# A change to a kernel

A Trainium2 kernel in Tile. Each change is traced through the code before it is run; then its result is given, and at the end why.

## The inputs

From the reference program:

~~~python
D_MODEL = 1024
BATCH = 1
SEQ = 2048
DEPTH = 1
GRID_W = 64
HEAD_DIM = 64
NA_HEADS = D_MODEL // 256
NA_WIDTH = NA_HEADS * HEAD_DIM
NA_KR_MAX = 8
NA_KC = 16
MLA_HEADS = D_MODEL // 128
MLA_NOPE = 64
MLA_ROPE = 32
MLA_V = 64
MLA_Q_RANK = 384
MLA_KV_RANK = 256
MLA_WIDTH = MLA_HEADS * MLA_V
ROPE_THETA = 10000.0
Q_BLOCK = 128
CONV_WIDTH = D_MODEL // 4
CONV_K = 3
D_MIX = NA_WIDTH + MLA_WIDTH + CONV_WIDTH
D_IN = 3 * NA_WIDTH + MLA_Q_RANK + MLA_KV_RANK + MLA_ROPE + 3 * CONV_WIDTH
OUT_GROUPS = D_MIX // HEAD_DIM
D_FF = -(-8 * D_MODEL // (3 * 256)) * 256
EPS = 1e-6
kernel_name = 'hybrid_na_mla_shortconv_encoder'
_drawn_inputs = setup_inputs
def setup_inputs(seed: int = 0) -> dict:
    key = jax.random.key(seed)
    ks = jax.random.split(key, 24)
    f32 = jnp.float32
    def dense(k, shape, fan_in, mult=1.0):
        return jax.random.normal(k, shape, f32) * (mult * fan_in ** -0.5)
    def gain(k, shape):
        return 1.0 + 0.05 * jax.random.normal(k, shape, f32)
    def small(k, shape, s):
        return s * jax.random.normal(k, shape, f32)
    L = DEPTH
    return {
        'x': jax.random.normal(ks[0], (BATCH, SEQ, D_MODEL), f32),
        'c': jax.random.normal(ks[1], (BATCH, D_MODEL), f32),
        'positions': jnp.broadcast_to(jnp.arange(SEQ, dtype=jnp.int32), (BATCH, SEQ)),
        'norm1_g': gain(ks[2], (L, D_MODEL)),
        'norm2_g': gain(ks[3], (L, D_MODEL)),
        'w_ada': dense(ks[4], (L, D_MODEL, 6 * D_MODEL), D_MODEL, 0.5),
        'b_ada': small(ks[5], (L, 6 * D_MODEL), 0.02),
        'w_in': dense(ks[6], (L, D_MODEL, D_IN), D_MODEL),
        'na_q_g': gain(ks[7], (L, HEAD_DIM)),
        'na_k_g': gain(ks[8], (L, HEAD_DIM)),
        'na_rpb': small(ks[9], (L, NA_HEADS, 2 * NA_KR_MAX - 1, 2 * NA_KC - 1), 0.05),
        'mla_q_a_g': gain(ks[10], (L, MLA_Q_RANK)),
        'mla_kv_a_g': gain(ks[11], (L, MLA_KV_RANK)),
        'mla_w_uq': dense(ks[12], (L, MLA_Q_RANK, MLA_HEADS * (MLA_NOPE + MLA_ROPE)), MLA_Q_RANK),
        'mla_w_ukv': dense(ks[13], (L, MLA_KV_RANK, MLA_HEADS * (MLA_NOPE + MLA_V)), MLA_KV_RANK),
        'mla_qn_g': gain(ks[14], (L, MLA_NOPE)),
        'mla_kn_g': gain(ks[15], (L, MLA_NOPE)),
        'mla_qr_g': gain(ks[16], (L, MLA_ROPE)),
        'mla_kr_g': gain(ks[17], (L, MLA_ROPE)),
        'conv_w': dense(ks[18], (L, CONV_K, CONV_WIDTH), CONV_K),
        'conv_b': small(ks[19], (L, CONV_WIDTH), 0.02),
        'out_norm_g': gain(ks[20], (L, D_MIX)),
        'w_out': dense(ks[21], (L, D_MIX, D_MODEL), D_MIX),
        'w_gu': dense(ks[22], (L, D_MODEL, 2 * D_FF), D_MODEL),
        'w_down': dense(ks[23], (L, D_FF, D_MODEL), D_FF),
    }
def setup_inputs(seed=0):
    import zlib
    import numpy as np
    out = dict(_drawn_inputs(seed))
    spreads = {}
    factors = {'norm1_g': 3.715,
     'norm2_g': 4.034,
     'na_q_g': 8.0,
     'na_k_g': 8.0,
     'na_rpb': 8.0,
     'mla_q_a_g': 8.0,
     'mla_kv_a_g': 5.076,
     'mla_qn_g': 8.0,
     'mla_kn_g': 8.0,
     'mla_qr_g': 8.0,
     'mla_kr_g': 8.0,
     'conv_b': 64.0,
     'out_norm_g': 4.079}
    for name, (base, spread) in spreads.items():
        noise = np.random.default_rng([zlib.crc32(name.encode()), seed]).standard_normal(out[name].shape)
        drawn = base * np.exp(spread * noise) if base else spread * noise
        out[name] = __import__('jax').numpy.asarray(drawn.astype(out[name].dtype))
    for name, factor in factors.items():
        out[name] = (out[name] * factor).astype(out[name].dtype)
    return out
~~~

## The kernel

This version passes the check below. Parts that the changes do not touch are left out, as marked.

~~~python
import math
from collections import deque
from contextlib import ExitStack
from functools import partial
import numpy as np
import concourse.bass as bass
import concourse.tile as tile
from concourse import mybir
from concourse.masks import make_identity
from concourse._compat import with_exitstack
F32 = mybir.dt.float32
F32R = mybir.dt.float32r
BF16 = mybir.dt.bfloat16
I32 = mybir.dt.int32
AF = mybir.ActivationFunctionType
ALU = mybir.AluOpType
AX = mybir.AxisListType
ET = mybir.EngineType
PSUM = bass.MemoryType.PSUM
DRAM = bass.MemoryType.DRAM
P = 128
T = 2048
D = 1024
KD = D // P
CH = 512
NCH = T // CH
NTT = CH // P
HD = 64
NAH = 4
MH = 8
NOPE = 64
ROPE = 32
QKD = NOPE + ROPE
QR = 384
KVR = 256
FF = 2816
NFF = FF // P
EPS = 1e-6
GW = 64
NEG = -1.0e30
MAGIC = 12582912.0
C_BADA = 0
C_C = 48
C_N1 = 56
C_N2 = 64
C_ON = 72
C_CB = 80
C_CW = 82
C_QA = 88
C_KVA = 91
C_NQ = 93
C_NK = 94
C_QN = 95
C_KN = 96
NCOL = 97
RWIN = [(0, 11), (4, 15), (12, 15), (20, 12)]
CWIN = [(0, 24), (8, 32), (24, 32), (40, 24)]
RCAT = [0, 1, 1, 2]
CCAT = [0, 1, 1, 2]
BCOL = {}
# ... lines 61 to 66 left out
NBC = _o
@with_exitstack
def encoder_trunk(ctx: ExitStack, tc: tile.TileContext, x, cols, pos, inv, rg, ind, sel, b_ada, w_ada, w_adat, crow, w_in, w_conv3,
# ... lines 70 to 72 left out
    dma = nc.sync.dma_start
    const = ctx.enter_context(tc.tile_pool(name="const", bufs=1))
    dram = ctx.enter_context(tc.tile_pool(name="dram", bufs=1, space=DRAM))
    def scratch(shape, name):
        return dram.tile(shape, F32, name=name)
# ... lines 78 to 85 left out
    nqh, nql = scratch([NAH * HD, T], "nqh"), scratch([NAH * HD, T], "nql")
    nkhd, nkld = scratch([NAH * HD, T], "nkhd"), scratch([NAH * HD, T], "nkld")
    nvt = scratch([T, NAH * HD], "nvt")
    ident = const.tile([P, P], F32, name="ident")
    make_identity(nc, ident)
    mh = const.tile([P, 16], F32, name="mh")
    g.memset(mh, -0.5)
    ones_f = const.tile([P, P], F32, name="ones_f")
    g.memset(ones_f, 1.0)
    ones_r = const.tile([P, 2], F32R, name="ones_r")
    g.memset(ones_r.bitcast(F32), 1.0)
    colt = const.tile([P, NCOL], F32, name="colt")
    dma(colt, cols)
    a1 = const.tile([P, KD], F32, name="a1")
    b1 = const.tile([P, KD], F32, name="b1")
    a2 = const.tile([P, KD], F32, name="a2")
    b2 = const.tile([P, KD], F32, name="b2")
    g1b = const.tile([P, D], F32, name="g1b")
    g2b = const.tile([P, D], F32, name="g2b")
    gnq = const.tile([P, 1], F32, name="gnq")
    v.tensor_scalar(gnq, colt[:, C_NQ:C_NQ + 1], HD ** -0.5, None, ALU.mult)
    cact = const.tile([P, KD], F32, name="cact")
    s.activation(cact, colt[:, C_C:C_C + KD], AF.Silu)
    def rstd(dst, ssq, n, inv_n):
        g.tensor_scalar(dst, ssq, inv_n, EPS, ALU.mult, ALU.add)
        g.tensor_tensor(out=dst, in0=dst, in1=mh[:, 0:1].broadcast_to([P, n]), op=ALU.pow)
    with ExitStack() as c1:
        mk = lambda name, bufs, **kw: c1.enter_context(tc.tile_pool(name=name, bufs=bufs, reuse_waits="tile", **kw))
# ... lines 114 to 128 left out
        def bank_mm():
            return banks["mm"].tile([P, CH], F32, name="mm")
        def bank_tp():
            return banks["tp"].tile([P, CH], F32, name="tp")
        def rstd_n(dst, ssq, n, inv_n):
            t = small.tile([P, 32], F32, name="nt")
            u = small.tile([P, 32], F32, name="nu")
            v.tensor_scalar(t[:, :n], ssq, inv_n, EPS, ALU.mult, ALU.add)
            s.activation(u[:, :n], t[:, :n], AF.Sqrt)
            v.reciprocal(u[:, :n], u[:, :n])
            w = small.tile([P, 32], F32, name="nw")
            v.tensor_tensor(out=w[:, :n], in0=u[:, :n], in1=u[:, :n], op=ALU.mult)
            v.scalar_tensor_tensor(w[:, :n], w[:, :n], -0.5, t[:, :n], ALU.mult, ALU.mult)
            v.scalar_tensor_tensor(dst, w[:, :n], 1.5, u[:, :n], ALU.add, ALU.mult)
        def ada_load(i, f, e):
            wt = ada.tile([P, D], F32, name="wt")
            r0 = (2 * i + e) * D + f * P
            dma(wt, w_adat[r0:r0 + P])
            return wt
        def ada_cols(i, f, wt, e, a_, b_, gcol):
            su = small.tile([P, 1], F32, name="su")
            v.scalar_tensor_tensor(wt, wt, 1.0, cb, ALU.mult, ALU.mult, accum_out=su)
            b0 = C_BADA + (3 * i + e) * KD + f
            if e == 0:
                v.tensor_tensor(out=b_[:, f:f + 1], in0=su, in1=colt[:, b0:b0 + 1], op=ALU.add)
            else:
                v.scalar_tensor_tensor(a_[:, f:f + 1], su, 1.0, colt[:, b0:b0 + 1], ALU.add, ALU.add)
                v.tensor_tensor(out=a_[:, f:f + 1], in0=a_[:, f:f + 1], in1=colt[:, gcol + f:gcol + f + 1], op=ALU.mult)
        def ada_rows(dst, c0, j):
            js = slice(j * CH, (j + 1) * CH)
            st = {}
            def load(k0):
                if k0 == 0:
                    dma(dst[:, js], b_ada[:, c0 + j * CH:c0 + (j + 1) * CH].broadcast_to([P, CH]))
                    st["acc"] = adacc.tile([P, CH], F32, name="acc")
                acc = st["acc"]
                wt = ada.tile([P, 2, CH], F32, name="wt")
# ... lines 166 to 172 left out
            def put():
                ps = bank_tp()
                pe.matmul(ps, ones_f, st["acc"], start=True, stop=True)
                v.tensor_tensor(out=dst[:, js], in0=dst[:, js], in1=ps, op=ALU.add)
            return [partial(load, k0) for k0 in range(0, KD, 2)] + [lambda: None, lambda: None, put]
        NT = T // P
        qta = tabs.tile([P, NT, ROPE], F32, name="qta")
        qtb = tabs.tile([P, NT, ROPE], F32, name="qtb")
        kta = tabs.tile([P, NT, ROPE], F32, name="kta")
        ktb = tabs.tile([P, NT, ROPE], F32, name="ktb")
        def rope_tables():
            neg = tm.tile([1, T], F32, name="neg", tag="qk")
            g.memset(neg, -1.0)
            dma(krh[ROPE:ROPE + 1, :], neg)
            posi = small.tile([P, NT], I32, name="posi", bufs=1)
            dma(posi, pos)
            posf = small.tile([P, NT], F32, name="posf", bufs=1)
            v.tensor_copy(posf, posi)
            invt = small.tile([P, 16], F32, name="invt", bufs=1)
            dma(invt, inv.broadcast_to([P, 16]))
            rgt = tm.tile([P, 2 * ROPE], F32, name="rgt", tag="qrr")
            dma(rgt, rg.broadcast_to([P, 2 * ROPE]))
            ang = tm.tile([P, NT, 16], F32, name="ang", tag="qn")
            v.tensor_tensor(out=ang, in0=posf[:, :, None].broadcast_to([P, NT, 16]),
                            in1=invt[:, None, :].broadcast_to([P, NT, 16]), op=ALU.mult)
            rn = tm.tile([P, NT, 16], F32, name="rn", tag="qrp")
# ... lines 199 to 207 left out
            sn = tm.tile([P, NT, 16], F32, name="sn", tag="qr2")
            cs = tm.tile([P, NT, 16], F32, name="cs", tag="kr2")
# ... lines 210 to 220 left out
        def split_w(raw, kk, n, eng=v):
            hi = wh.tile([P, 2, CH], F32R, name="whi")
            lo = wh.tile([P, 2, CH], F32R, name="wlo")
            s.activation(hi[:, :kk, :n], raw[:, :kk, :n], AF.Copy)
            eng.tensor_tensor(out=lo[:, :kk, :n], in0=raw[:, :kk, :n], in1=hi[:, :kk, :n].bitcast(F32),
                              op=ALU.subtract)
            return hi, lo
        def load_raw(parts):
            raw = wr.tile([P, 2, CH], F32, name="raw")
            for off, w, ap in parts:
                dma(raw[:, :ap.shape[0] // P, off:off + w], ap.rearrange("(k p) n -> p k n", p=P))
            return raw
        stream, loaded, split, taken = [], [], [], [0]
        def load_upto(n):
            while len(loaded) < min(n, len(stream)):
                loaded.append(load_raw(stream[len(loaded)][0]))
        def split_upto(n, eng=v):
            while len(split) < min(n, len(stream)):
                _, kk, w = stream[len(split)]
                split.append(split_w(loaded[len(split)], kk, w, eng))
        def weights_next():
            i = taken[0]
            taken[0] += 1
            load_upto(i + 5)
            split_upto(i + 3)
            return split[i]
        side, slow, ticks = deque(), deque(), [0]
        def tick():
            if side:
                side.popleft()()
            ticks[0] += 1
            if slow and ticks[0] % 2 == 0:
                slow.popleft()()
        def later(n):
            side.extend([lambda: None] * n)
        def tok_major(ps, hT, nk, n, k, hi, lo):
            first, last = k == 0, k == nk - 1
            th, tl = hT[k]
            def low(t):
                pe.matmul(ps[t][:, :n], tl[:, t * P:(t + 1) * P], hi, start=False, stop=last)
# ... lines 261 to 266 left out
            if not last:
                for t in range(NTT):
                    low(t)
        def steps(nk):
            ks = [0] + list(range(nk % 2 or 2, nk + 1, 2))
            return [(a, b - a) for a, b in zip(ks, ks[1:])]
        def proj(hT, nk, n, before=None):
            ps = [bank_mm() for _ in range(NTT)]
            for k0, kk in steps(nk):
                hi, lo = weights_next()
                for k in range(kk):
                    if before:
                        before(k0 + k)
                    tok_major(ps, hT, nk, n, k0 + k, hi[:, k, :n], lo[:, k, :n])
                    tick()
            return ps
        def transposes(src, w):
            tp = bank_tp()
            for t in range(NTT):
                pe.transpose(out=tp[:w, t * P:(t + 1) * P], in_=src(t), identity=ident)
            return tp
        def split_scaled(tp, hi, lo, gcol, w=P):
            s.activation(hi, tp, AF.Copy, scale=gcol)
            v.scalar_tensor_tensor(lo, tp, gcol, hi.bitcast(F32), ALU.mult, ALU.subtract)
        def cols_of(w, c0, n):
            return lambda k0, kk: [(0, n, w[k0 * P:(k0 + kk) * P, c0:c0 + n])]
        def load_x(c, t, xt):
            xx = xp.tile([P, D], F32, name="xx")
            dma(xx, x[c * CH + t * P:c * CH + (t + 1) * P, :])
            xt.append(xx)
        def stats_x(xt):
            ssx = small.tile([P, NTT], F32, name="ssx")
            for t in range(NTT):
                junk = junkp.tile([P, D], BF16, name="junk", tag="sq", bufs=2)
                s.activation(junk, xt[t], AF.Square, accum_out=ssx[:, t:t + 1])
            rx = small.tile([P, NTT], F32, name="rx")
            rstd_n(rx, ssx, NTT, 1.0 / D)
            return rx
        def scale_x(xt, rx, c0=0, c1=D):
            for t in range(NTT):
                v.tensor_scalar(xt[t][:, c0:c1], xt[t][:, c0:c1], rx[:, t:t + 1], None, ALU.mult)
        def flip_x(xt, f):
            return transposes(lambda t: xt[t][:, f * P:(f + 1) * P], P)
        def modulate(tp, hT, f, eng):
            th = hp.tile([P, CH], F32R, name="hh")
            tl = hp.tile([P, CH], F32R, name="hl")
            s.activation(th, tp, AF.Identity, scale=a1[:, f:f + 1], bias=b1[:, f:f + 1])
            hf = junkp.tile([P, CH], F32, name="hf", bufs=2)
            v.tensor_scalar(hf, tp, a1[:, f:f + 1], b1[:, f:f + 1], ALU.mult, ALU.add)
            eng.tensor_tensor(out=tl, in0=hf, in1=th.bitcast(F32), op=ALU.subtract)
            hT.append((th, tl))
        def p_cq(c, ps):
            cq = tm.tile([P, NTT, QR], F32, name="cq")
            ss = small.tile([P, NTT], F32, name="ssq")
            for t in range(NTT):
                junk = junkp.tile([P, D], BF16, name="junk", tag="sq", bufs=2)
                v.tensor_copy(cq[:, t], ps[t][:, :QR])
                s.activation(junk[:, :QR], cq[:, t], AF.Square, accum_out=ss[:, t:t + 1])
            rs = small.tile([P, NTT], F32, name="rsq")
            rstd_n(rs, ss, NTT, 1.0 / QR)
            for t in range(NTT):
                v.tensor_scalar(cq[:, t], cq[:, t], rs[:, t:t + 1], None, ALU.mult)
            return cq
        def t_cq(c, cq, cqT):
            def flip(k):
                tp = transposes(lambda t: cq[:, t, k * P:(k + 1) * P], P)
                th = latq.tile([P, CH], F32R, name="cqh")
                tl = latq.tile([P, CH], F32R, name="cql")
                split_scaled(tp, th, tl, colt[:, C_QA + k:C_QA + k + 1])
                cqT.append((th, tl))
            side.extend(partial(flip, k) for k in range(QR // P))
        NKV = KVR + ROPE
        def p_ckv(c, hT):
            ps = proj(hT, KD, NKV)
            ckv = tm.tile([P, NTT, NKV], F32, name="ckv")
            ss = small.tile([P, 2 * NTT], F32, name="ssk")
            for t in range(NTT):
                junk = junkp.tile([P, D], BF16, name="junk", tag="sq", bufs=2)
# ... lines 345 to 348 left out
            rs = small.tile([P, 2 * NTT], F32, name="rsk")
# ... lines 350 to 354 left out
            kr = tm.tile([P, NTT, ROPE], F32, name="kr")
            kr2 = tm.tile([P, NTT, ROPE], F32, name="kr2")
# ... lines 357 to 363 left out
        def t_ckv(c, a, ckvT):
            ckv, kr = a
            csl = slice(c * CH, (c + 1) * CH)
            def flip(k):
                tp = transposes(lambda t: ckv[:, t, k * P:(k + 1) * P], P)
                th = lat.tile([P, CH], F32R, name="ckh")
                tl = lat.tile([P, CH], F32R, name="ckl")
                split_scaled(tp, th, tl, colt[:, C_KVA + k:C_KVA + k + 1])
                ckvT.append((th, tl))
            def flip_r():
                tp = transposes(lambda t: kr[:, t], ROPE)
                eh = ev.tile([P, CH], F32R, name="eh")
                el = ev.tile([P, CH], F32R, name="el")
                s.activation(eh[:ROPE], tp[:ROPE], AF.Copy)
                v.tensor_tensor(out=el[:ROPE], in0=tp[:ROPE], in1=eh[:ROPE].bitcast(F32), op=ALU.subtract)
                dma(krh[:ROPE, csl], eh[:ROPE].bitcast(F32))
                dma(krl[:, csl], el[:ROPE].bitcast(F32))
            side.extend([partial(flip, 0), partial(flip, 1), flip_r])
        def heads_norm(ps):
            qk = tm.tile([P, NTT, CH], F32, name="qk")
            ss = small.tile([P, NTT, 8], F32, name="ssn")
            for t in range(NTT):
                s.activation(qk[:, t], ps[t], AF.Copy)
                sq = junkp.tile([P, CH], F32, name="sq", tag="sq", bufs=2)
                s.activation(sq, qk[:, t], AF.Square)
                v.reduce_sum(ss[:, t], sq.rearrange("p (h d) -> p h d", d=HD), axis=AX.X)
            rs = small.tile([P, NTT, 8], F32, name="rsn")
# ... lines 391 to 396 left out
        def p_nqk(c, hT):
            return heads_norm(proj(hT, KD, CH))
        def t_nqk(c, qk):
            csl = slice(c * CH, (c + 1) * CH)
            def flip(j):
                tp = transposes(lambda t: qk[:, t, j * P:(j + 1) * P], P)
                eh = ev.tile([P, CH], F32R, name="eh")
                el = ev.tile([P, CH], F32R, name="el")
                if j < 2:
                    tv = tp.rearrange("p (r a b) -> p a r b", a=4, b=16)
                    ehv = eh.rearrange("p (a r b) -> p a r b", a=4, b=16)
                    s.activation(ehv, tv, AF.Copy, scale=gnq)
                    tg = junkp.tile([P, CH], F32, name="hf", bufs=2)
                    v.tensor_scalar(tg.rearrange("p (a r b) -> p a r b", a=4, b=16), tv, gnq, None, ALU.mult)
                    g.tensor_tensor(out=el, in0=tg, in1=eh.bitcast(F32), op=ALU.subtract)
                else:
                    split_scaled(tp, eh, el, colt[:, C_NK:C_NK + 1])
                psl = slice((j % 2) * P, (j % 2 + 1) * P)
                dma((nqh if j < 2 else nkhd)[psl, csl], eh.bitcast(F32))
                dma((nql if j < 2 else nkld)[psl, csl], el.bitcast(F32))
            side.extend(partial(flip, j) for j in range(4))
        def p_nv(c, hT):
            csl = slice(c * CH, (c + 1) * CH)
            ps = proj(hT, KD, KVR)
            nv = tm.tile([P, NTT, KVR], F32, name="nv", tag="cq")
            for t in range(NTT):
                s.activation(nv[:, t], ps[t][:, :KVR], AF.Copy)
            dma(nvt[csl, :].rearrange("(t p) d -> p t d", p=P), nv)
        carry = {}
        def w_conv(j, k0):
            return [(0, 3 * P, w_conv3[k0 * P:(k0 + 2) * P, j * 3 * P:(j + 1) * 3 * P])]
        def feat_major(ps, hT, k, hi, lo):
            first, last = k == 0, k == KD - 1
            th, tl = hT[k]
            for i in range(3):
                sl = slice(i * P, (i + 1) * P)
                pe.matmul(ps[i], hi[:, sl], th, start=first, stop=False)
                pe.matmul(ps[i], lo[:, sl], th, start=False, stop=False)
                pe.matmul(ps[i], hi[:, sl], tl, start=False, stop=last)
        def p_conv(c, hT, j):
            ps = [bank_mm() for _ in range(3)]
            for k0 in range(0, KD, 2):
                hi, lo = weights_next()
                for k in range(2):
                    feat_major(ps, hT, k0 + k, hi[:, k], lo[:, k])
                    tick()
            conv(c, j, ps)
        def conv(c, j, ps):
            tok0 = c * CH
            ut = cv.tile([P, CH + 4], F32, name="ut")
            gb = cv.tile([P, CH + 2], F32, name="gb")
            cu = cv.tile([P, 4], F32, name=f"cu{j}")
# ... lines 449 to 454 left out
            gc = junkp.tile([P, CH], F32, name="hf", bufs=2)
# ... lines 456 to 466 left out
            y = cv.tile([P, CH + 2], F32, name="y")
# ... lines 468 to 474 left out
        def p_uq(c, cqT, grp):
            ps = proj(cqT, QR // P, QR)
            ss = small.tile([P, 2, NTT * 4], F32, name="ssu")
            qn = tm.tile([P, NTT, 4, NOPE], F32, name="qn")
            qrp = tm.tile([P, NTT, 4, ROPE], F32, name="qrp")
            for t in range(NTT):
# ... lines 481 to 483 left out
                sq = junkp.tile([P, CH], F32, name="sq", tag="sq", bufs=2)
# ... lines 485 to 490 left out
            rs = small.tile([P, 2, NTT * 4], F32, name="rsu")
            rstd_n(rs[:, 0], ss[:, 0], NTT * 4, 1.0 / NOPE)
            rstd_n(rs[:, 1], ss[:, 1], NTT * 4, 1.0 / ROPE)
            qrr = tm.tile([P, NTT, 4, ROPE], F32, name="qrr")
            qr2 = tm.tile([P, NTT, 4, ROPE], F32, name="qr2")
# ... lines 496 to 507 left out
        def t_uq(c, a, grp):
            qn, qrr = a
            csl = slice(c * CH, (c + 1) * CH)
            def flip(j):
                tp = transposes(lambda t: qn[:, t, 2 * j:2 * j + 2].rearrange("p h d -> p (h d)"), P)
                eh = ev.tile([P, CH], F32R, name="eh")
                el = ev.tile([P, CH], F32R, name="el")
                split_scaled(tp, eh, el, colt[:, C_QN:C_QN + 1])
                psl = slice((grp * 2 + j) * P, (grp * 2 + j + 1) * P)
                dma(qnh[psl, csl], eh.bitcast(F32))
                dma(qnl[psl, csl], el.bitcast(F32))
            def flip_r():
                tp = transposes(lambda t: qrr[:, t].rearrange("p h d -> p (h d)"), P)
                eh = ev.tile([P, CH], F32R, name="eh")
                el = ev.tile([P, CH], F32R, name="el")
                s.activation(eh, tp, AF.Copy)
                v.tensor_tensor(out=el, in0=tp, in1=eh.bitcast(F32), op=ALU.subtract)
                psl = slice(grp * P, (grp + 1) * P)
                dma(qrh[psl, csl], eh.bitcast(F32))
                dma(qrl[psl, csl], el.bitcast(F32))
            side.extend([partial(flip, 0), partial(flip, 1), flip_r])
        def p_kn(c, ckvT):
            return heads_norm(proj(ckvT, 2, CH))
        def t_kn(c, kn):
            csl = slice(c * CH, (c + 1) * CH)
            def flip(j):
                tp = transposes(lambda t: kn[:, t, j * P:(j + 1) * P], P)
                eh = ev.tile([P, CH], F32R, name="eh")
                el = ev.tile([P, CH], F32R, name="el")
                split_scaled(tp, eh, el, colt[:, C_KN:C_KN + 1])
                psl = slice(j * P, (j + 1) * P)
                dma(knh[psl, csl], eh.bitcast(F32))
                dma(knl[psl, csl], el.bitcast(F32))
            side.extend(partial(flip, j) for j in range(4))
        def p_v(c, ckvT):
            ps = proj(ckvT, 2, CH)
            for t in range(NTT):
                vt = ev.tile([P, MH, HD], F32, name="vt")
                s.activation(vt, ps[t].rearrange("p (h d) -> p h d", d=HD), AF.Copy)
                dma(vd[:, :, c * NTT + t, :], vt)
        def queue_w(parts, nk, n):
            for k0, kk in steps(nk):
                stream.append((parts(k0, kk), kk, n))
        w_cq = cols_of(w_in, 768, QR)
        for k0 in range(0, KD, 2):
            stream += [(w_cq(k0, 2), 2, QR), (w_conv(0, k0), 2, 3 * P)]
        for c in range(NCH):
# ... lines 555 to 562 left out
            for j in range(1 if c == 0 else 0, 2):
                queue_w(lambda k0, kk, j=j: w_conv(j, k0), KD, 3 * P)
            queue_w(cols_of(w_ukv, CH, CH), 2, CH)
        cb = adacc.tile([P, D], F32, name="cb")
        hT = []
        with ExitStack() as c0:
            for name, n in (("mm", 7), ("tp", 1)):
                banks[name] = c0.enter_context(tc.tile_pool(name=name + "0", bufs=n, reuse_waits="tile", space=PSUM))
            with tc.manual_schedule(engines={ET.PE, ET.Activation, ET.DVE, ET.Pool, ET.SP}):
                dma(cb, crow.broadcast_to([P, D]))
                xt = []
# ... lines 574 to 584 left out
                for f in range(KD):
                    k = f % 2
                    load_upto(f + 3)
                    for e, wt in enumerate(wts.pop(f)):
                        ada_cols(0, f, wt, e, a1, b1, C_N1)
                    if f + 2 < KD:
# ... lines 591 to 608 left out
        banks.update(mm=mk("pmm", 6, space=PSUM), tp=mk("ptp", 2, space=PSUM))
        rest = [lambda f=f, e=e: ada_cols(1, f, ada_load(1, f, e), e, a2, b2, C_N2)
                for f in range(KD) for e in range(2)]
        for d, c0 in ((g1b, 2 * D), (g2b, 5 * D)):
            for j in range(2):
                rest += ada_rows(d, c0, j)
        def flip_h(xt, hT, ahead):
            if len(hT) < min(KD, ahead):
                f = len(hT)
                modulate(flip_x(xt, f), hT, f, g if f % 2 else v)
        def drain():
            while side:
                tick()
        with tc.manual_schedule(engines={ET.PE, ET.SP}):
            for c in range(NCH):
                lastc = c == NCH - 1
                if c:
                    xt, hT = xn, hn
                    cq = p_cq(c, proj(hT, KD, QR, lambda k: flip_h(xt, hT, k + 3)))
                else:
                    rope_tables()
                drain()
                if not lastc:
                    xn, hn = [], []
                    slow.extendleft([lambda xn=xn: scale_x(xn, stats_x(xn))]
                                    + [partial(load_x, c + 1, t, xn) for t in reversed(range(NTT))])
                kv = p_ckv(c, hT)
# ... lines 636 to 656 left out
                if not lastc:
                    later(5 - len(side))
                    side.extend([partial(flip_h, xn, hn, KD)] * 5)
                p_conv(c, hT, 1)
# ... lines 661 to 663 left out
    SC = QKD ** -0.5
    c4 = ctx.enter_context(ExitStack())
    mk4 = lambda name, bufs, **kw: c4.enter_context(tc.tile_pool(name=name, bufs=bufs, reuse_waits="tile", **kw))
    with ExitStack() as c3:
        mk3 = lambda name, bufs, **kw: c3.enter_context(tc.tile_pool(name=name, bufs=bufs, reuse_waits="tile", **kw))
# ... lines 669 to 671 left out
        def load_head(h):
            hd = hds[h % 2]
            qh = hd.tile([QKD + 1, T], F32R, name="qh")
            ql = hd.tile([QKD, T], F32R, name="ql")
            kh = hd.tile([QKD + 1, T], F32R, name="kh")
            kl = hd.tile([QKD, T], F32R, name="kl")
            vt = hd.tile([P, T // P, HD], F32, name="vt")
            ns, rs = slice(h * NOPE, (h + 1) * NOPE), slice(h * ROPE, (h + 1) * ROPE)
            dma(qh[:NOPE].bitcast(F32), qnh[ns])
            dma(qh[NOPE:QKD].bitcast(F32), qrh[rs])
            dma(kh[:NOPE].bitcast(F32), knh[ns])
            dma(kh[NOPE:QKD + 1].bitcast(F32), krh)
            dma(ql[:NOPE].bitcast(F32), qnl[ns])
            dma(ql[NOPE:].bitcast(F32), qrl[rs])
            dma(kl[:NOPE].bitcast(F32), knl[ns])
            dma(kl[NOPE:QKD].bitcast(F32), krl)
            dma(vt, vd[:, h])
            heads[h] = (qh, ql, kh, kl, vt)
        pmx = mk3("pmx", 1, space=PSUM)
        def max_step(h, qc, j, mx):
            qh, _, kh = heads[h][:3]
            t, i = j // 2, j % 2
            qs = qh[:QKD, qc * CH + t * P:qc * CH + (t + 1) * P]
            ps = pmx.tile([P, 2, CH], F32, name="ps")
            for e in range(2):
                kc = (2 * i + e) * CH
                pe.matmul(ps[:, e], qs, kh[:QKD, kc:kc + CH], start=True, stop=True)
            v.reduce_max(mx[:, t, i:i + 1], ps.rearrange("p a b -> p (a b)"), axis=AX.X)
        def new_max():
            return mxp.tile([P, NTT, 2], F32, name="mx")
        mla = [(h, qc) for h in range(MH) for qc in range(NCH)]
        mxs = {}
        with ExitStack() as c2:
            mk = lambda name, bufs, **kw: c2.enter_context(tc.tile_pool(name=name, bufs=bufs, reuse_waits="tile", **kw))
            nkp = [mk("nka", 1)]
            nqp = mk("nqp", 1)
            nvp = mk("nvp", 2)
# ... lines 709 to 716 left out
            NKW = max(n for _, n in RWIN) * GW
            bias, nks, nqs, vts, ots = {}, {}, {}, {}, {}
            def load_rows(r):
                heads_of = lambda ap, c0, n: ap.rearrange("(h p) n -> p h n", p=HD)[:, :, c0:c0 + n]
                r0, n = RWIN[r][0] * GW, RWIN[r][1] * GW
                nk = nkp[r % 2].tile([P, 2, NAH, NKW], F32R, name="nk")
                nq = nqp.tile([P, NAH, CH], F32R, name="nq")
                for e in range(2):
                    ps = slice(e * HD, (e + 1) * HD)
                    for i, src in enumerate((nkhd, nkld)):
                        dma(nk[ps, i, :, :n].bitcast(F32), heads_of(src, r0, n))
                    dma(nq[ps].bitcast(F32), heads_of((nqh, nql)[e], r * CH, CH))
                nks[r], nqs[r] = nk, nq
            def load_unit(r, cg):
                r0, nr = RWIN[r]
                c0, wc = CWIN[cg]
                vt = nvp.tile([P, 4, NAH * HD], F32, name="nvt")
                rows = nvt.rearrange("(r q) d -> q r d", q=GW)[c0:c0 + wc]
                for e in range(4):
                    n = len(range(e, nr, 4))
                    dma(vt[e * wc:(e + 1) * wc, :n], rows[:, r0 + e:r0 + nr:4])
                vts[(r, cg)] = vt
                key = (RCAT[r], CCAT[cg])
                if key not in bias:
                    bo, bn = BCOL[key]
                    bt = nbp.tile([P, NAH, bn], F32, name=f"bt{CCAT[cg]}")
                    dma(bt, nbias[:, NAH * bo:NAH * (bo + bn)].rearrange("p (h n) -> p h n", h=NAH))
                    bias[key] = bt
            def scores(r, cg, h):
                r0, nr = RWIN[r]
                c0, wc = CWIN[cg]
                nkeys = nr * wc
                sp = pss.tile([P, CH], F32, name="sp")
                qs = nqs[r][:, h, cg * P:(cg + 1) * P]
                for i in range(2):
                    kw = nks[r][:, i, h].rearrange("p (r q) -> p r q", q=GW)[:, :nr, c0:c0 + wc]
                    pe.matmul(sp[:, :nkeys], qs, kw, start=i == 0, stop=i == 1)
                sb = nw.tile([P, 480], F32, name="sb")
                v.tensor_tensor(out=sb[:, :nkeys], in0=sp[:, :nkeys], in1=bias[(RCAT[r], CCAT[cg])][:, h], op=ALU.add)
                mx = nsm.tile([P, 1], F32, name="mx")
                v.tensor_reduce(mx, sb[:, :nkeys], axis=AX.X, op=ALU.max, negate=True)
                pr = nw.tile([P, 480], F32, name="pr")
                sm = nsm.tile([P, 1], F32, name="sm")
                s.activation(pr[:, :nkeys], sb[:, :nkeys], AF.Exp, bias=mx, accum_out=sm)
                ri = nsm.tile([P, 1], F32, name="ri")
                v.reciprocal(ri, sm)
                (g if h % 2 else v).tensor_scalar(pr[:, :nkeys], pr[:, :nkeys], ri, None, ALU.mult)
                return pr
            def kts(r, cg):
                nr, wc = RWIN[r][1], CWIN[cg][1]
                return [(i * wc, min(4, nr - i) * wc) for i in range(0, nr, 4)]
            def flip(r, cg, h, pr):
                kt = kts(r, cg)
                tp = pst.tile([P, CH], F32, name="tp")
                for j, (o, n) in enumerate(kt):
                    pe.transpose(out=tp[:n, j * P:(j + 1) * P], in_=pr[:, o:o + n], identity=ident)
                pt = nw.tile([P, 4, P], F32, name="pt")
                n0 = kt[0][1]
                nf = sum(1 for _, n in kt if n == n0)
                s.activation(pt[:n0, :nf], tp[:n0, :nf * P].rearrange("p (j q) -> p j q", q=P), AF.Copy)
                if nf < len(kt):
                    n = kt[-1][1]
                    s.activation(pt[:n, nf], tp[:n, nf * P:(nf + 1) * P], AF.Copy)
                return pt
            def values(r, cg, h, pt):
                kt = kts(r, cg)
                op = pso.tile([P, CH], F32, name="op")
                for j, (o, n) in enumerate(kt):
                    pe.matmul(op[:HD, :P], vts[(r, cg)][:n, j, h * HD:(h + 1) * HD], pt[:n, j], start=j == 0,
                              stop=j == len(kt) - 1)
                if cg == 0:
                    ots[h] = nop.tile([HD, CH], F32, name=f"ot{h}")
                s.activation(ots[h].rearrange("p (r q) -> p r q", q=GW)[:, :, cg * 16:(cg + 1) * 16],
                             op[:HD, :P].rearrange("p (r q) -> p r q", q=16), AF.Copy)
                if cg == 3:
                    dma(mixT[h * HD:(h + 1) * HD, r * CH:(r + 1) * CH], ots[h])
            with tc.high_priority():
                load_rows(0)
                load_unit(0, 0)
            units = [(r, cg, h) for r in range(4) for cg in range(4) for h in range(NAH)]
            prs, pts = {}, {}
            S1, S2 = 3, 5
            M0 = len(units) - 22
            for i in range(len(units) + S2):
                if M0 <= i < M0 + 16:
                    u, j = mla[(i - M0) // 8], (i - M0) % 8
                    if j == 0:
                        mxs[u] = new_max()
                    max_step(*u, j, mxs[u])
                if i < len(units):
                    r, cg, h = units[i]
                    if h == 0:
                        if cg == 1 and r + 1 < 4:
                            load_rows(r + 1)
                        if i:
                            load_unit(r, cg)
                        if (r, cg) == (2, 0):
                            load_head(0)
                    prs[i] = scores(*units[i])
                if 0 <= i - S1 < len(units):
                    pts[i - S1] = flip(*units[i - S1], prs.pop(i - S1))
                if 0 <= i - S2 < len(units):
                    values(*units[i - S2], pts.pop(i - S2))
        mk = mk3
# ... lines 821 to 834 left out
        def tmp(dt=F32):
            return t2.tile([P, CH], dt, name="t2")
        indr = sqp.tile([P, KD * 16], F32R, name="indr")
        selr = sqp.tile([48, KD * P], F32R, name="selr")
        rhl = sqp.tile([48, CH], F32R, name="rhl")
# ... lines 840 to 847 left out
        def dw_load(w, gb, row0, n, half, k0):
            hs = slice(half * CH, (half + 1) * CH)
            kk = min(2, n - k0)
            raw = dwr.tile([P, 2, CH], F32, name="draw")
            dma(raw[:, :kk], w[row0 + k0 * P:row0 + (k0 + kk) * P, hs].rearrange("(k p) n -> p k n", p=P))
            g.tensor_tensor(out=raw[:, :kk], in0=raw[:, :kk], in1=gb[:, None, hs].broadcast_to([P, kk, CH]),
                            op=ALU.mult)
            return raw, kk
        def mix_in(c, pool, bank, res, adders, per, bper):
            csl = slice(c * CH, (c + 1) * CH)
            mh_ = pool.tile([P, KD, CH], F32R, name="th")
            ml_ = pool.tile([P, KD, CH], F32R, name="tl")
            e2 = sqp.tile([16, CH], F32, name="e2")
            g.memset(e2, EPS)
            dma(e2[4:12], s2d[:, csl])
            lat = xnp.tile([P, NTT, CH], F32, name="xn")
            halves = lambda ap: ap.rearrange("(f p) n -> p f n", p=P)
            def load(f0):
                f1 = f0 + 2
                dma(mh_[:, f0:f1].bitcast(F32), halves(mixT[f0 * P:f1 * P, csl]))
                if 2 <= f0 < 6:
                    dma(lat[:, f0 - 2:f1 - 2], halves(mixU[(f0 - 2) * P:(f1 - 2) * P, csl]))
# ... lines 870 to 874 left out
            def stats():
                f, sqh, sql = sqs.pop(0)
                fs = slice(f * 16, (f + 1) * 16)
                pe.matmul(st[:16], indr[:, fs], sqh, start=f == order[0], stop=False)
                pe.matmul(st[:16], indr[:, fs], sql, start=False, stop=f == order[-1])
            for i, f in enumerate(order):
                raw = mh_[:, f].bitcast(F32)
                if 2 <= f < 6:
# ... lines 883 to 895 left out
                if i % per == per - 1:
                    yield
                    while len(sqs) > per:
                        stats()
            yield
# ... lines 901 to 903 left out
            v2 = tmp()
            v.scalar_tensor_tensor(v2[:16], st[:16], 1.0 / HD, e2, ALU.mult, ALU.add)
            s.activation(e2, v2[:16], AF.Ln)
            r2 = tmp()
# ... lines 908 to 927 left out
        NP = T // P // 2
        def gather_max(u):
            m4 = mxp.tile([P, NTT], F32, name="m4")
            v.reduce_max(m4, mxs.pop(u), axis=AX.X)
            return m4
        def put_max(u, m4):
            h, qc = u
            qh = heads[h][0]
            tp = pmi.tile([P, CH], F32, name="mi")
            pe.transpose(out=tp[:NTT, :P], in_=m4, identity=ident)
            mr = mxp.tile([NTT, P], F32R, name="mr")
            v.tensor_copy(mr, tp[:NTT, :P])
            dma(qh[QKD:QKD + 1, qc * CH:(qc + 1) * CH].bitcast(F32).rearrange("o (a b) -> o a b", a=NTT),
                mr.bitcast(F32))
        def pv(u, kp, tl):
            vt = heads[u[0]][4]
            for e in range(2):
                pe.matmul(tl["op"][e * HD:(e + 1) * HD], vt[:, 2 * kp + e], tl["p"][kp][:, e], start=kp == 0,
                          stop=kp == NP - 1, skip_group_check=True)
        def finish(u, tl):
            h, qc = u
            qsl = slice(qc * CH, (qc + 1) * CH)
            o = mo.tile([P, CH], F32, name="o", bufs=2)
            s.activation(o, tl["op"], AF.Copy)
            dma(mixT[256 + h * HD:256 + (h + 1) * HD, qsl], o[:HD])
            dma(mixU[h * HD:(h + 1) * HD, qsl], o[HD:])
        def sums(u, tl, stage):
            h, qc = u
            acc = tl["acc"]
            if u == mla[-1] and stage < 3:
                pass
            elif u == mla[-1] and stage == 3:
                tl["sp"] = pmi.tile([P, CH], F32, name="mi")
# ... lines 961 to 964 left out
            elif stage == 1:
                tl["ah"] = mo.tile([P, CH], F32R, name="ah")
                s.activation(tl["ah"], acc[:, 0], AF.Copy)
            elif stage == 2:
                tl["al"] = mo.tile([P, CH], F32R, name="al")
                g.tensor_tensor(out=tl["al"], in0=acc[:, 0], in1=tl["ah"].bitcast(F32), op=ALU.subtract)
            elif stage == 3:
                tl["sp"] = pmi.tile([P, CH], F32, name="mi")
                pe.matmul(tl["sp"][:1], ones_r[:, 0:1], tl["ah"], start=True, stop=False)
                pe.matmul(tl["sp"][:1], ones_r[:, 0:1], tl["al"], start=False, stop=True)
            else:
                s2 = ms.tile([1, CH], F32, name="s2")
                s.activation(s2, tl["sp"][:1], AF.Square, scale=math.sqrt(EPS))
                dma(s2d[h:h + 1, qc * CH:(qc + 1) * CH], s2)
        def score(u, kp):
            h, qc = u
            qh, ql, kh, kl, _ = heads[h]
            qsl = slice(qc * CH, (qc + 1) * CH)
            st = pst.tile([P, 2, CH], F32, name="st")
            for e in range(2):
                ks = slice((2 * kp + e) * P, (2 * kp + e + 1) * P)
                pe.matmul(st[:, e], kh[:, ks], qh[:, qsl], start=True, stop=False)
                pe.matmul(st[:, e], kh[:QKD, ks], ql[:, qsl], start=False, stop=False)
                pe.matmul(st[:, e], kl[:, ks], qh[:QKD, qsl], start=False, stop=True)
            return st
        def weights(u, kp, st, tl):
            p = pw.tile([P, 2, CH], F32, name="p32")
            s.activation(p, st, AF.Exp, scale=SC)
            tl["p"][kp] = p
        def add_sums(kp, tl):
            acc, p = tl["acc"], tl["p"]
            if kp:
                a = p[0] if kp == 1 else acc
                g.tensor_tensor(out=acc[:, 0], in0=a[:, 0], in1=p[kp][:, 0], op=ALU.add)
                v.tensor_tensor(out=acc[:, 1], in0=a[:, 1], in1=p[kp][:, 1], op=ALU.add)
# ... lines 1000 to 1005 left out
        with tc.manual_schedule(engines={ET.PE, ET.Activation, ET.DVE, ET.Pool}):
            for n in range(0, nslots + 6, 2):
# ... lines 1008 to 1012 left out
                if u:
                    h, qc = u
                    if kp == 0:
                        state[u] = dict(p={}, op=None, acc=acp.tile([P, 2, CH], F32, name="acc"))
# ... lines 1017 to 1028 left out
                if n and n - 2 < nslots:
                    pu, pk = mla[(n - 2) // NP], (n - 2) % NP
                    ptl = state[pu]
                    if pk == 0:
                        ptl["op"] = pso.tile([P, CH], F32, name="op")
# ... lines 1034 to 1053 left out
                if ui == len(mla) - 3 and kp == NP - 2:
                    mT = []
                    spare = pmx.tile([P, 2, CH], F32, name="ps")
# ... lines 1057 to 1065 left out
    mk = mk4
# ... lines 1067 to 1074 left out
    bank = lambda: pgu.tile([P, CH], F32, name="gu")
    def dw_prep(raw, kk):
        hi = wsp.tile([P, 2, CH], F32R, name="whi")
        lo = wsp.tile([P, 2, CH], F32R, name="wlo")
        s.activation(hi[:, :kk], raw[:, :kk], AF.Copy)
        v.tensor_tensor(out=lo[:, :kk], in0=raw[:, :kk], in1=hi[:, :kk].bitcast(F32), op=ALU.subtract)
        return hi, lo
    def gate_load(ff, u):
        raw = dwr.tile([P, KD, P], F32, name="draw")
        dma(raw, w_gu[:, u * FF + ff * P:u * FF + (ff + 1) * P].rearrange("(k p) n -> p k n", p=P))
        return (raw,)
    def gate_prep(raw):
        hi = wsp.tile([P, KD, P], F32R, name="whi")
        lo = wsp.tile([P, KD, P], F32R, name="wlo")
        s.activation(hi, raw, AF.Copy)
        v.tensor_tensor(out=lo, in0=raw, in1=hi.bitcast(F32), op=ALU.subtract)
        return hi, lo
    GS = 4
    groups = [(f0, min(GS, NFF - f0)) for f0 in range(0, NFF, GS)]
    stream, loaded, split = [], list(pre), []
    def rows_of(w, gb, row0, n):
        for half in range(2):
            for k0 in range(0, n, 2):
                stream.append((dw_load, dw_prep, (w, gb, row0, n, half, k0)))
    def early(c):
        return 1 <= c < NCH - 1
# ... lines 1101 to 1111 left out
    def weights_next():
        i = taken[0]
        taken[0] += 1
        while len(loaded) < min(i + 3, len(stream)):
            ld, _, args = stream[len(loaded)]
            loaded.append(ld(*args))
        while len(split) < min(i + 2, len(stream)):
            j = len(split)
            split.append(stream[j][1](*loaded[j]))
        return split[i]
    def step(side, n=1):
        for _ in range(n):
            next(side, None)
    def accumulate(lhs, x1, side, n_side=1, done=None):
        n = len(lhs)
        blocks = [(half, k0) for half in range(2) for k0 in range(0, n, 2)]
        for i, (half, k0) in enumerate(blocks):
            hs = slice(half * CH, (half + 1) * CH)
            if k0 == 0:
                ps = [pacc.tile([P, CH], F32, name="pa") for _ in range(NTT)]
# ... lines 1132 to 1149 left out
    def load_x1(c):
        x1 = []
        for t in range(NTT):
            xx = x1p[c % 2].tile([P, D], F32, name=f"x1_{t}")
            dma(xx, x[c * CH + t * P:c * CH + (t + 1) * P, :])
            x1.append(xx)
        return x1
    def norm2(x1, res):
        ss = small.tile([P, NTT, 2], F32, name="ss3")
# ... lines 1159 to 1161 left out
        s1 = small.tile([P, NTT], F32, name="s13")
        v.reduce_sum(s1, ss, axis=AX.X)
        rs = small.tile([P, NTT], F32, name="rs3")
        rstd(rs, s1, NTT, 1.0 / D)
        hh = tTa.tile([P, KD, CH], F32R, name="th")
        hl = tTa.tile([P, KD, CH], F32R, name="tl")
        xns = []
        for hf in range(2):
            xn = xnp.tile([P, NTT, CH], F32, name="xn")
# ... lines 1171 to 1188 left out
    def gate_up(h2, side):
        for u in range(2):
# ... lines 1191 to 1197 left out
            if u == 0:
                sg = sgp.tile([P, CH], F32, name="sg")
# ... lines 1200 to 1203 left out
        ah = actp.tile([P, CH], F32R, name="ah")
        al = actp.tile([P, CH], F32R, name="al")
# ... lines 1206 to 1209 left out
    with tc.manual_schedule(engines={ET.PE, ET.SP}):
        x1s, mTs, h2s = {}, {0: mT}, {c: [] for c in range(NCH)}
        def mix(c):
            mTs[c] = []
            return mix_in(c, tTb, bank, mTs[c], (v, g), 2, 2)
        def out_proj(c, side, n_side):
            x1s[c] = accumulate(mTs[c], lambda: load_x1(c), side, n_side)
            for _ in side:
                pass
        out_proj(0, mix(1), 1)
        out_proj(1, norm2(x1s[0], h2s[0]), 1)
        def store(c, half):
            hs = slice(half * CH, (half + 1) * CH)
            for t in range(NTT):
                dma(out[c * CH + t * P:c * CH + (t + 1) * P, hs], x1s[c][t][:, hs])
# ... lines 1225 to 1275 left out
def _group_table():
    t = np.zeros((P, KD, 16), np.float32)
    for f in range(KD):
        t[:HD, f, 2 * f] = 1.0
        t[HD:, f, 2 * f + 1] = 1.0
    return t
def _layout(i):
# ... lines 1283 to 1289 left out
    return {
# ... lines 1291 to 1296 left out
        "sel": np.tile(np.ascontiguousarray(_group_table().transpose(2, 1, 0)).reshape(16, KD * P), (3, 1)),
# ... lines 1298 to 1310 left out
def kernel(**inputs):
# ... lines 1312 to 1315 left out
    for name, a in _layout(inputs).items():
        a = np.ascontiguousarray(a)
        arrays[f"in_{name}"] = a
        args.append(nc.dram_tensor(f"in_{name}", a.shape, mybir.dt.from_np(a.dtype), kind="ExternalInput").ap())
    o = nc.dram_tensor("out_0", (T, D), F32, kind="ExternalOutput").ap()
# ... lines 1321 to 1325 left out
~~~

## The check

Each version is built for the chip and then run in the instruction-level simulator with its race detector on. The run must end, and the outputs must be finite and agree with the reference within bounds. A version can fail by a data race, a semaphore race, a deadlock, NaN or inf, wrong values, a read of memory that it has not written, or a refusal by the build. The simulator fills memory that was never written with NaN and refuses most reads of bytes that still belong to an earlier tile. Tile gives a tile its slot at its first write; tiles of one tag take their slots in the order in which the code first writes them, while other ready work may be reordered; a deadlock over slots is found when the kernel is built.

## Change 1, to the kernel above

~~~diff
--- before.py
+++ after.py
@@ -704,8 +704,8 @@
         with ExitStack() as c2:
             mk = lambda name, bufs, **kw: c2.enter_context(tc.tile_pool(name=name, bufs=bufs, reuse_waits="tile", **kw))
             nkp = [mk("nka", 1)]
-            nqp = mk("nqp", 1)
-            nvp = mk("nvp", 2)
+            nqp = mk("nqp", 3)
+            nvp = mk("nvp", 3)
             nbp = mk("nbp", 1)
             nw = mk("nw", 3)
             nsm = mk("nsm", 6)
@@ -716,20 +716,22 @@
             pso = mk("pso", 2, space=PSUM)
             NKW = max(n for _, n in RWIN) * GW
             bias, nks, nqs, vts, ots = {}, {}, {}, {}, {}
+            def heads_of(ap, c0, n):
+                return ap.rearrange("(h p) n -> p h n", p=HD)[:, :, c0:c0 + n]
             def load_rows(r):
-                heads_of = lambda ap, c0, n: ap.rearrange("(h p) n -> p h n", p=HD)[:, :, c0:c0 + n]
                 r0, n = RWIN[r][0] * GW, RWIN[r][1] * GW
                 nk = nkp[r % 2].tile([P, 2, NAH, NKW], F32R, name="nk")
-                nq = nqp.tile([P, NAH, CH], F32R, name="nq")
-                for e in range(2):
-                    ps = slice(e * HD, (e + 1) * HD)
-                    for i, src in enumerate((nkhd, nkld)):
-                        dma(nk[ps, i, :, :n].bitcast(F32), heads_of(src, r0, n))
-                    dma(nq[ps].bitcast(F32), heads_of((nqh, nql)[e], r * CH, CH))
-                nks[r], nqs[r] = nk, nq
+                for i, src in enumerate((nkhd, nkld)):
+                    for e in range(2):
+                        dma(nk[e * HD:(e + 1) * HD, i, :, :n].bitcast(F32), heads_of(src, r0, n))
+                nks[r] = nk
             def load_unit(r, cg):
                 r0, nr = RWIN[r]
                 c0, wc = CWIN[cg]
+                nq = nqp.tile([P, NAH, P], F32R, name="nq")
+                for e in range(2):
+                    dma(nq[e * HD:(e + 1) * HD].bitcast(F32), heads_of((nqh, nql)[e], r * CH + cg * P, P))
+                nqs[(r, cg)] = nq
                 vt = nvp.tile([P, 4, NAH * HD], F32, name="nvt")
                 rows = nvt.rearrange("(r q) d -> q r d", q=GW)[c0:c0 + wc]
                 for e in range(4):
@@ -747,7 +749,7 @@
                 c0, wc = CWIN[cg]
                 nkeys = nr * wc
                 sp = pss.tile([P, CH], F32, name="sp")
-                qs = nqs[r][:, h, cg * P:(cg + 1) * P]
+                qs = nqs[(r, cg)][:, h]
                 for i in range(2):
                     kw = nks[r][:, i, h].rearrange("p (r q) -> p r q", q=GW)[:, :nr, c0:c0 + wc]
                     pe.matmul(sp[:, :nkeys], qs, kw, start=i == 0, stop=i == 1)
@@ -790,33 +792,34 @@
                              op[:HD, :P].rearrange("p (r q) -> p r q", q=16), AF.Copy)
                 if cg == 3:
                     dma(mixT[h * HD:(h + 1) * HD, r * CH:(r + 1) * CH], ots[h])
-            with tc.high_priority():
-                load_rows(0)
-                load_unit(0, 0)
             units = [(r, cg, h) for r in range(4) for cg in range(4) for h in range(NAH)]
             prs, pts = {}, {}
             S1, S2 = 3, 5
             M0 = len(units) - 22
-            for i in range(len(units) + S2):
-                if M0 <= i < M0 + 16:
-                    u, j = mla[(i - M0) // 8], (i - M0) % 8
-                    if j == 0:
-                        mxs[u] = new_max()
-                    max_step(*u, j, mxs[u])
-                if i < len(units):
-                    r, cg, h = units[i]
-                    if h == 0:
-                        if cg == 1 and r + 1 < 4:
+            with tc.manual_schedule(engines={ET.SP}):
+                with tc.high_priority():
+                    load_rows(0)
+                    load_unit(0, 0)
+                    load_unit(0, 1)
+                for i in range(len(units) + S2):
+                    if M0 <= i < M0 + 16:
+                        u, j = mla[(i - M0) // 8], (i - M0) % 8
+                        if j == 0:
+                            mxs[u] = new_max()
+                        max_step(*u, j, mxs[u])
+                    if i < len(units):
+                        r, cg, h = units[i]
+                        if h == 1 and i + 8 < len(units):
+                            load_unit(*units[i + 8][:2])
+                        if (cg, h) == (1, 0) and r + 1 < 4:
                             load_rows(r + 1)
-                        if i:
-                            load_unit(r, cg)
-                        if (r, cg) == (2, 0):
+                        if (r, cg, h) == (2, 0, 0):
                             load_head(0)
-                    prs[i] = scores(*units[i])
-                if 0 <= i - S1 < len(units):
-                    pts[i - S1] = flip(*units[i - S1], prs.pop(i - S1))
-                if 0 <= i - S2 < len(units):
-                    values(*units[i - S2], pts.pop(i - S2))
+                        prs[i] = scores(*units[i])
+                    if 0 <= i - S1 < len(units):
+                        pts[i - S1] = flip(*units[i - S1], prs.pop(i - S1))
+                    if 0 <= i - S2 < len(units):
+                        values(*units[i - S2], pts.pop(i - S2))
         mk = mk3
         hds.append(mk("hdb", 1, side="right"))
         tTa = mk4("tTa", 1)
~~~

### Trace

1. The diff, in order.
   - Pools: `nqp` goes from 1 to 3 buffers and `nvp` from 2 to 3.
   - `heads_of` becomes a named function outside `load_rows`.
   - `load_rows` writes only `nk`, with the `i` and `e` loops swapped; `nqs[r]` is no longer set.
   - `load_unit` allocates `nq` as `[P, NAH, P]`, fills it by two DMAs and stores `nqs[(r, cg)]`.
   - `scores` reads `nqs[(r, cg)][:, h]`.
   - The unit loop moves inside `manual_schedule(engines={ET.SP})`. Units (0,0) and (0,1) are preloaded, and `load_unit` is called at `h == 1` for unit i+8.

2. Are the query bytes the same? Before, `qs` was columns `cg*P:(cg+1)*P` of a 512-column tile loaded from `r * CH`. Now the DMA takes `r * CH + cg * P`, width P. For r=2, cg=3 both name DRAM columns 1408..1535. Partitions 0..63 get `nqh` and 64..127 get `nql`, as before. The writer's `"p (a r b)"` view with a=4 and r·b=128 gives column group a to cg, so one group is one slice. `qs` is still [128 partitions, 128] F32R, starts at partition 0, and is legal as a stationary operand. Same values.

3. Does the `nk` reorder lose a piece? The pairs (i, e) = (0,0), (0,1), (1,0), (1,1) are all written, each to `:n` columns. `kw` reads `:nr` rows of 64 columns, so nr*64 = n at most. All four quarters are covered.

4. Is each unit loaded before its use in code? With h=1, i = 1, 5, ..., 61. The guard `i + 8 < 64` admits i up to 53.
   - i=1 loads unit 9 = (0,2), i=5 loads 13 = (0,3), i=9 loads 17 = (1,0).
   - i=29 loads 37 = (2,1), and i=53 loads 61 = (3,3).
   - With (0,0) and (0,1) preloaded, all 16 keys appear once. (0,2) is first read at i=8, and (3,3) at i=60.

   `load_rows(r+1)` runs at i = 4, 20, 36, and its rows are first read at 16, 32, 48. No key is missing.

5. Can a bias tile be replaced while code still reads the old one? `nbp` has one buffer, and the tags are bt0, bt1, bt2.
   - bt0: (1,0) is loaded at i=9; the old reads are units 0..3.
   - bt1: (1,1) is loaded at i=13; the old reads are units 4..11.
   - bt2: (1,2) is loaded at i=21; the old reads are units 12..15.
   - In row 2 the keys equal row 1's, so nothing is loaded.
   - Row 3: bt0 at i=41 after units 32..35; bt1 at i=45 after 36..43; bt2 at i=53 after 44..47.

   Every old reader precedes the replacing write in code, with the earlier call distance of two units accounted for. No DMA waits on a reader that needs that DMA.

6. Does the SP order form a cycle over `nvt`? Slots run s0, s1, s2 by unit. The load of (0,3) at i=5 needs s0, held by (0,0), whose last reader is `values` of unit 3, emitted at i=8. So SP stops at i=5. What does unit 3 need? Its `nq`, `nk`, bias and `nvt`, all from the preload. `load_rows(1)` at i=4 was issued ahead of the stop and uses `nkp[r % 2]`; the second pool is on left-out lines. Unit 3's values therefore proceed without SP, and PE, Activation and DVE are not held to code order here. The stop ends.

7. A middle trip, where stores share the queue: i=17 loads (1,2) into s0 and waits for `values` of units 12..15, emitted at i = 17..20. Those have cg=3, and their `dma(mixT...)` lines come behind the load on SP. Does any of units 12..15 wait for such a store? They write `ots[h]` tiles created at cg=0 of the same row, so no new `ot` slot is involved. The next `ot0` write comes from unit 16, at i=21. Then i=21's load of (1,3) takes s1 and waits for values 16..19 at i = 21..24. Those need the row-0 stores, which stand on SP at i = 17..20, ahead of that load. `load_rows(2)` at i=20 needs `nkp[0]`, last read by scores up to i=15. No cycle in this trip even with one `ot` buffer.

8. Last trips: i=49 loads (3,2). Unit indices 56..59 take the slot of (2,3), whose values 44..47 are emitted at i = 49..52, their row-2 stores behind the load, as in step 7. i=53 loads (3,3) into the slot of (3,0), units 48..51, emitted at i = 53..56; the row-2 stores on which `ot` reuse depends are at i = 49..52, ahead. Row-3 stores at i = 65..68 have no load behind them. `load_head(0)` at i=32 fills the first use of its pool and waits on no max step; `max_step` begins at M0 = 42, behind it. SP drains.

9. Does `nq` with three slots add a wait? Its readers are only scores. The load of (0,3) at i=5 reuses (0,0), whose scores are units 0..3, already emitted. This wait always closes before the `nvt` wait of the same call.

10. Is the reuse ordered between engines? Slot reuse is tracked by Tile with generated semaphores. The Trainium skill's DMA page says DMAs sharing an engine are not ordered by issue, and that the ordering comes from the completion semaphore. No hand-written semaphore is removed here. Each prefetch writes a separate tile object and `vts[(r, cg)]` keeps the older one by key, so `values` still reads the tile it was loaded into.

11. Space: `nq` goes from 4*512*4 = 8192 bytes to 3*2048 = 6144. `nvt` goes from 2*4096 to 3*4096. Net growth is 2048 bytes per partition. The big printed tiles: two `nk` at 30720, one head set near 36 KiB, biases 19200, `nw` 3*(1920+1920+2048) = 17664, constants near 10 KiB. That leaves tens of KiB under the roughly 208 KiB that the Trainium skill's SBUF page gives as usable, though pool lines 709 to 716 are left out.

12. Operand shapes: the two-side DMA is [64, 4, 128] against [64, 4, 128], with the partition in dim 0 and rows of 512 bytes. `high_priority` now sits inside a manual block; its effect on SP is not printed, but the code order inside it is already first.

13. Forecast: no fault found. The riskiest access is the prefetch into an `nvt` slot whose old readers come later in code, with `mixT` stores behind it on a fixed queue. It closes because `ots[h]` is made only at `cg == 0`, so the awaited values need no store that stands behind the load. A remaining doubt is how the builder takes a slot wait inside the manual queue.

Verdict before the run: it passes the check (chance of passing: 83 in 100).

### Result

The version passed the check.

## Why change 1 passed

A near version deadlocked:

~~~text
DeadlockException: Deadlock detected!
Tile nq_6654 (needed by I-6657, InstDMACopy from kernel.py::728) is waiting for a slot of tag 'nq' (without tag= or offset=, a tile's tag is its name) of pool 'nqp' (bufs=1); all of that tag's slots are held by nq_6568.
Tile sp_6931 (needed by I-6932, InstMatmult from kernel.py::753) is waiting for a slot of tag 'sp' (without tag= or offset=, a tile's tag is its name) of pool 'pss' (bufs=2); all of that tag's slots are held by sp_6874, sp_6906.
If the tiles on a line above must be live at the same time, raise bufs= for their tag or give some of them another tag.
  line 1322, in kernel: with tile.TileContext(nc, schedule_with_timeline_sim=True) as tc:
~~~

From that version to this one:

~~~diff
--- before.py
+++ after.py
@@ -705,5 +705,5 @@
             mk = lambda name, bufs, **kw: c2.enter_context(tc.tile_pool(name=name, bufs=bufs, reuse_waits="tile", **kw))
             nkp = [mk("nka", 1)]
-            nqp = mk("nqp", 1)
+            nqp = mk("nqp", 3)
             nvp = mk("nvp", 3)
             nbp = mk("nbp", 1)
@@ -717,18 +717,20 @@
             NKW = max(n for _, n in RWIN) * GW
             bias, nks, nqs, vts, ots = {}, {}, {}, {}, {}
+            def heads_of(ap, c0, n):
+                return ap.rearrange("(h p) n -> p h n", p=HD)[:, :, c0:c0 + n]
             def load_rows(r):
-                heads_of = lambda ap, c0, n: ap.rearrange("(h p) n -> p h n", p=HD)[:, :, c0:c0 + n]
                 r0, n = RWIN[r][0] * GW, RWIN[r][1] * GW
                 nk = nkp[r % 2].tile([P, 2, NAH, NKW], F32R, name="nk")
-                nq = nqp.tile([P, NAH, CH], F32R, name="nq")
-                for e in range(2):
-                    ps = slice(e * HD, (e + 1) * HD)
-                    for i, src in enumerate((nkhd, nkld)):
-                        dma(nk[ps, i, :, :n].bitcast(F32), heads_of(src, r0, n))
-                    dma(nq[ps].bitcast(F32), heads_of((nqh, nql)[e], r * CH, CH))
-                nks[r], nqs[r] = nk, nq
+                for i, src in enumerate((nkhd, nkld)):
+                    for e in range(2):
+                        dma(nk[e * HD:(e + 1) * HD, i, :, :n].bitcast(F32), heads_of(src, r0, n))
+                nks[r] = nk
             def load_unit(r, cg):
                 r0, nr = RWIN[r]
                 c0, wc = CWIN[cg]
+                nq = nqp.tile([P, NAH, P], F32R, name="nq")
+                for e in range(2):
+                    dma(nq[e * HD:(e + 1) * HD].bitcast(F32), heads_of((nqh, nql)[e], r * CH + cg * P, P))
+                nqs[(r, cg)] = nq
                 vt = nvp.tile([P, 4, NAH * HD], F32, name="nvt")
                 rows = nvt.rearrange("(r q) d -> q r d", q=GW)[c0:c0 + wc]
@@ -748,5 +750,5 @@
                 nkeys = nr * wc
                 sp = pss.tile([P, CH], F32, name="sp")
-                qs = nqs[r][:, h, cg * P:(cg + 1) * P]
+                qs = nqs[(r, cg)][:, h]
                 for i in range(2):
                     kw = nks[r][:, i, h].rearrange("p (r q) -> p r q", q=GW)[:, :nr, c0:c0 + wc]
~~~

The easiest break was an SP load that waits for readers which themselves need a later SP load. `manual_schedule(engines={ET.SP})` keeps SP in code order.

In the near version `load_rows` made one `nq` per row in a pool of one buffer. `load_rows(1)` stands at i=4; row 0's `nq` is read by scores up to unit 15. Units 12..15 have key (0, 2), and its bias tile is loaded by `load_unit(0, 3)` at i=5, behind the blocked DMA.

The message shows `nq_6654` waiting for `nq_6568`, and `sp_6931` waiting while two `sp` tiles stay held. Likely those are the scores of units 12 and 13, whose bias add cannot run, with unit 14 waiting for `pss`; the message names no units.

Here `nq = nqp.tile([P, NAH, P], F32R, name="nq")` stands in `load_unit`, with `nqp = mk("nqp", 3)`. The load of (0,3) takes the slot of (0,0), read only by units 0..3, all of whose inputs are ahead on SP. `load_rows` now waits on `nk` alone: i=20 needs the scores of units 0..15 and i=36 those of units 16..31, all fed by earlier loads.

The rule, that a fixed queue may wait only for readers fed by loads ahead of it, comes from the code, as does the bias link; the message shows the deadlock and two of its waits.

On a chip. No chip run of this version is shown, and a pass in the simulator leaves that open.

The trace in hindsight. The forecast was right. Step 9 decided it: `nq` is reused after scores 0..3, not after unit 15. Steps 6 to 8 close the `nvt` waits and the `mixT` stores in the same way. One gap: `load_rows(3)` at i=36, which waits for `nk` readers 16..31, was not followed; the last of those units is loaded at i=21, so it closes. Steps 6 and 7 rested on left-out lines for the second `nkp` pool. The result settles the open doubts about a slot wait inside the manual SP queue and about space; step 13 ranked `nvt` riskiest, while the near version broke on `nq`.

To carry over. When loads are put on a queue held in code order, check for each slot wait that every reader of the old tile gets all its inputs, bias tiles included, from loads ahead of the waiting one.
